# A change to a kernel

A Trainium2 kernel in raw Bass for eight cores. Each change is traced through the code before it is run; then its result is given, and at the end why.

## The inputs

From the reference program:

~~~python
D_MODEL = 1024
BATCH = 8
SEQ = 4096
DEPTH = 2
N_MEM = 256
HEAD_DIM = 64
MIX_HEADS = 12
MIX_WIDTH = MIX_HEADS * HEAD_DIM
MEM_HEADS = 4
MEM_WIDTH = MEM_HEADS * HEAD_DIM
CAT_WIDTH = MIX_WIDTH + MEM_WIDTH
D_FF = 2816
CONV_WIDTH = 4
LRU_C = 8.0
BLOCK_Q = 128
NORM_EPS = 1e-6
F32 = jnp.float32
kernel_name = "hybrid_rglru_fox_macaron_memxattn"
def setup_inputs(seed: int = 0) -> dict:
    key = jax.random.key(seed)
    ks = iter(jax.random.split(key, 40))
    n_lru = (DEPTH + 1) // 2
    n_fox = DEPTH // 2
    def nrm(shape, fan_in):
        return jax.random.normal(next(ks), shape, F32) * (fan_in ** -0.5)
    def gain(shape):
        return 1.0 + 0.1 * jax.random.normal(next(ks), shape, F32)
    def small(shape, s=0.1):
        return s * jax.random.normal(next(ks), shape, F32)
    x = jax.random.normal(next(ks), (BATCH, SEQ, D_MODEL), F32)
    mem = jax.random.normal(next(ks), (BATCH, N_MEM, D_MODEL), F32)
    u = jax.random.uniform(next(ks), (n_lru, MIX_WIDTH), F32, minval=0.9, maxval=0.999)
    a0 = u ** (1.0 / LRU_C)
    lru_lambda = jnp.log(a0) - jnp.log1p(-a0)
    return {
        "x": x,
        "mem": mem,
        "mem_norm_g": gain((D_MODEL,)),
        "mem_w_kv": nrm((D_MODEL, 2 * MEM_WIDTH), D_MODEL),
        "mem_k_norm_g": gain((HEAD_DIM,)),
        "ffn1_norm_g": gain((DEPTH, D_MODEL)),
        "ffn1_w_in": nrm((DEPTH, D_MODEL, 2 * D_FF), D_MODEL),
        "ffn1_w_out": nrm((DEPTH, D_FF, D_MODEL), D_FF),
        "mix_norm_g": gain((DEPTH, D_MODEL)),
        "mix_w_out": nrm((DEPTH, CAT_WIDTH, D_MODEL), CAT_WIDTH),
        "memq_norm_g": gain((DEPTH, HEAD_DIM)),
        "ffn2_norm_g": gain((DEPTH, D_MODEL)),
        "ffn2_w_in": nrm((DEPTH, D_MODEL, 2 * D_FF), D_MODEL),
        "ffn2_w_out": nrm((DEPTH, D_FF, D_MODEL), D_FF),
        "lru_w_in": nrm((n_lru, D_MODEL, 2 * MIX_WIDTH + MEM_WIDTH), D_MODEL),
        "lru_conv_w": nrm((n_lru, CONV_WIDTH, MIX_WIDTH), CONV_WIDTH),
        "lru_conv_b": small((n_lru, MIX_WIDTH), 0.01),
        "lru_w_rg": nrm((n_lru, MIX_HEADS, HEAD_DIM, HEAD_DIM), HEAD_DIM),
        "lru_b_rg": small((n_lru, MIX_WIDTH)),
        "lru_w_ig": nrm((n_lru, MIX_HEADS, HEAD_DIM, HEAD_DIM), HEAD_DIM),
        "lru_b_ig": small((n_lru, MIX_WIDTH)),
        "lru_lambda": lru_lambda,
        "fox_w_in": nrm((n_fox, D_MODEL, 3 * MIX_WIDTH + MIX_HEADS + MEM_WIDTH), D_MODEL),
        "fox_b_f": jax.random.uniform(next(ks), (n_fox, MIX_HEADS), F32, minval=1.0, maxval=6.0),
        "fox_q_norm_g": gain((n_fox, HEAD_DIM)),
        "fox_k_norm_g": gain((n_fox, HEAD_DIM)),
    }
~~~

## The kernel

This version passes the check below. Parts that the changes do not touch are left out, as marked.

~~~python
import contextlib
import itertools
import numpy as np
import concourse.bass as bass
import concourse.mybir as mybir
from concourse.bass_utils import run_bass_kernel_spmd
F32 = mybir.dt.float32
BF16 = mybir.dt.bfloat16
AF = mybir.ActivationFunctionType
ALU = mybir.AluOpType
D = 1024
S = 4096
DFF = 2816
NMEM = 256
HD = 64
MIXW = 768
KC = D // 128
FC = DFF // 128
EPS = 1e-6
S_TILES = S // 512
TT = 512
HALF = 0.5
class Buf:
    __slots__ = ("ap", "lw", "rd", "name", "al", "n")
    def __init__(self, ap, name=""):
        self.ap = ap if isinstance(ap, bass.AP) else ap[:]
        self.lw = None
        self.rd = {}
        self.name = name
        self.al = ()
class Q:
    def __init__(self, name, sem, is_pe=False):
        self.name = name
        self.sem = sem
        self.is_pe = is_pe
        self.count = 0
        self.prog = []
        self.waited = {}
        self.dma_sems = []
        self.dma_vals = []
        self.dma_toks = []
        self.dma_next = 0
        self.t = 0.0
LAT = 0.12
class FW:
    def __init__(self, nc, stack, n_dma_sems):
# ... lines 47 to 50 left out
        for name, is_pe in (("pe", True), ("act", False), ("dve", False), ("pool", False), ("sp", False)):
            sem = stack.enter_context(nc.semaphore(f"prog_{name}"))
            self.q[name] = Q(name, sem, is_pe)
        for name, n in n_dma_sems.items():
            q = self.q[name]
            for i in range(n):
                q.dma_sems.append(stack.enter_context(nc.semaphore(f"dma_{name}_{i}")))
                q.dma_vals.append(0)
                q.dma_toks.append(None)
    def _tokens(self, reads, writes):
        for b in reads:
            if b.lw is not None:
# ... lines 63 to 66 left out
        for b in writes:
# ... lines 68 to 70 left out
            for o in b.al:
                if o.lw is not None:
                    yield o.lw
                yield from o.rd.values()
    def ready(self, reads, writes):
        t = 0.0
        for tok in self._tokens(reads, writes):
            if tok[3] > t:
                t = tok[3]
        return t + LAT
    def _deps(self, q, reads, writes, extra=()):
        deps = {}
        t = 0.0
# ... lines 84 to 89 left out
        for k, (sem, val, owner, _) in deps.items():
# ... lines 91 to 96 left out
        return t
    def op(self, qname, fn, reads=(), writes=(), signal=True, cost=0.3):
        q = self.q[qname]
        t = self._deps(q, reads, writes)
        q.t = max(q.t, t) + cost
        if signal:
            q.count += 1
            tok = (q.sem, q.count, q, q.t)
        else:
            tok = (q.sem, q.count + 1, q, q.t)
        q.prog.append(("op", fn, signal))
        for b in writes:
            b.lw = tok
            b.rd = {}
        for b in reads:
            b.rd[q.name] = tok
    def dma(self, qname, out_ap, in_ap, reads=(), writes=(), nbytes=0):
        q = self.q[qname]
        i = q.dma_next
        q.dma_next = (i + 1) % len(q.dma_sems)
        sem = q.dma_sems[i]
        cur = q.dma_vals[i]
        extra = [q.dma_toks[i]] if cur > 0 else []
        t = self._deps(q, reads, writes, extra)
        q.t = max(q.t, t) + 0.06
        self.dma_free = max(self.dma_free, q.t) + nbytes / 250e3
        q.dma_vals[i] = cur + 16
        tok = (sem, cur + 16, None, self.dma_free + 2.0)
        q.dma_toks[i] = tok
        q.prog.append(("dma", out_ap, in_ap, sem))
        for b in writes:
            b.lw = tok
            b.rd = {}
        for b in reads:
            b.rd[("dma", id(sem))] = tok
    def finish(self):
        for name in ("sp", "act", "pool"):
            q = self.q[name]
            for sem, val in zip(q.dma_sems, q.dma_vals):
                if val > 0 and q.waited.get(id(sem), 0) < val:
                    q.prog.append(("wait", sem, val))
    def replay(self, qname, eng):
        q = self.q[qname]
        for item in q.prog:
            if item[0] == "wait":
                eng.wait_ge(item[1], item[2])
            elif item[0] == "op":
                inst = item[1](eng)
                if item[2]:
                    inst.then_inc(q.sem, 1)
            else:
                eng.dma_start(out=item[1], in_=item[2]).then_inc(item[3], 16)
class Ring:
    def __init__(self, bufs):
        self.bufs = bufs
        self.i = 0
        self.held = None
        self.pend = []
    def next(self):
        while True:
            b = self.bufs[self.i]
            self.i = (self.i + 1) % len(self.bufs)
            if b is not self.held:
                return b
WT_ELEMS = 2048
def weight_specs():
    sp = []
    for L in range(2):
        for nm, src_in, src_out in (("f1", "ffn1_w_in", "ffn1_w_out"), ("f2", "ffn2_w_in", "ffn2_w_out")):
            for g in range(DFF // 256):
                sp.append(((nm + "i", L, "g", g), src_in, L, g * 256, 256, 0, 8))
                sp.append(((nm + "i", L, "u", g), src_in, L, DFF + g * 256, 256, 0, 8))
            for oc in range(8):
                sp.append(((nm + "o", L, oc, 0), src_out, L, oc * 128, 128, 0, 11))
                sp.append(((nm + "o", L, oc, 1), src_out, L, oc * 128, 128, 11, 11))
        for g in range(4):
            sp.append((("mo", L, g), "mix_w_out", L, g * 256, 256, 0, 8))
    for g in range(7):
        sp.append((("mi", 0, g), "lru_w_in", 0, g * 256, 256, 0, 8))
    for g in range(6):
        sp.append((("mi", 1, g), "fox_w_in", 0, g * 256, 256, 0, 8))
    for g in range(3):
        sp.append((("mv", g), "fox_w_in", 0, 1536 + g * 256, 256, 0, 8))
    sp.append((("mf",), "fox_w_in", 0, 2304, 12, 0, 8))
    sp.append((("mq",), "fox_w_in", 0, 2316, 256, 0, 8))
    for g in range(2):
        sp.append((("kv", g), "mem_w_kv", None, g * 256, 256, 0, 8))
    sp.append((("gates",), None, None, 0, 128, 0, 12))
    return sp
def pack_weights(inp):
    sp = weight_specs()
    out = np.zeros((len(sp), 128, WT_ELEMS), np.float32)
    for i, (key, src, L, c0, ncols, k0, nk) in enumerate(sp):
        if key[0] == "gates":
            for c in range(6):
                for j, nm in ((0, "lru_w_rg"), (1, "lru_w_ig")):
                    blk = inp[nm][0]
                    o = (2 * c + j) * 128
                    out[i, 0:64, o:o + 64] = blk[2 * c]
                    out[i, 64:128, o + 64:o + 128] = blk[2 * c + 1]
            continue
        W = inp[src]
        if L is not None:
            W = W[L]
        Wr = W.reshape(W.shape[0] // 128, 128, W.shape[1])
        t = Wr[k0:k0 + nk, :, c0:c0 + ncols]
        out[i, :, :nk * ncols] = np.transpose(t, (1, 0, 2)).reshape(128, nk * ncols)
    return out
def vec_cols():
    cols = {}
    n = 0
    for L in range(2):
        for nm in ("ffn1_norm_g", "mix_norm_g", "ffn2_norm_g"):
            cols[(nm, L)] = n
            n += 8
    for nm, w in (("mem_norm_g", 8), ("mem_k_norm_g", 1), (("memq_norm_g", 0), 1), (("memq_norm_g", 1), 1),
                  ("conv_w", 24), ("conv_b", 6), ("b_rg", 6), ("b_ig", 6), ("lam", 6), ("b_f", 1),
                  ("fox_q_g", 1), ("fox_k_g", 1)):
        cols[nm] = n
        n += w
    cols["_n"] = n
    return cols
def pack_vecs(inp):
    cols = vec_cols()
    v = np.zeros((128, cols["_n"]), np.float32)
    def fm(a):
        return a.reshape(-1, 128).T
    for L in range(2):
        for nm in ("ffn1_norm_g", "mix_norm_g", "ffn2_norm_g"):
            v[:, cols[(nm, L)]:cols[(nm, L)] + 8] = fm(inp[nm][L])
    v[:, cols["mem_norm_g"]:cols["mem_norm_g"] + 8] = fm(inp["mem_norm_g"])
    rep = lambda a: np.concatenate([a, a])
    v[:, cols["mem_k_norm_g"]] = rep(inp["mem_k_norm_g"])
    for L in range(2):
        v[:, cols[("memq_norm_g", L)]] = rep(inp["memq_norm_g"][L])
    for tap in range(4):
        v[:, cols["conv_w"] + tap * 6: cols["conv_w"] + tap * 6 + 6] = fm(inp["lru_conv_w"][0, tap])
    v[:, cols["conv_b"]:cols["conv_b"] + 6] = fm(inp["lru_conv_b"][0])
    v[:, cols["b_rg"]:cols["b_rg"] + 6] = fm(inp["lru_b_rg"][0])
    v[:, cols["b_ig"]:cols["b_ig"] + 6] = fm(inp["lru_b_ig"][0])
    v[:, cols["lam"]:cols["lam"] + 6] = fm(inp["lru_lambda"][0])
    v[0:12, cols["b_f"]] = inp["fox_b_f"][0]
    v[:, cols["fox_q_g"]] = rep(inp["fox_q_norm_g"][0])
    v[:, cols["fox_k_g"]] = rep(inp["fox_k_norm_g"][0])
    return v
NEG = -240000.0
CB = {"ones": 0, "blk": 128, "ident": 256, "tri": 384, "sel": 512, "_n": 524}
def make_consts():
    cb = np.zeros((128, CB["_n"]), np.float32)
    cb[:, 0:128] = 1.0
    cb[0:64, 128:192] = 1.0
    cb[64:128, 192:256] = 1.0
    cb[:, 256:384] = np.eye(128, dtype=np.float32)
    cb[:, 384:512] = np.where(np.arange(128)[:, None] <= np.arange(128)[None, :], 0.0, NEG)
    for j in range(3):
        for h in range(12):
            cb[32 * j + h, 512 + h] = 1.0
    return {"constb": cb, "ident": np.eye(128, dtype=np.float32)}
def need(rd=(), wr=(), eng="pe"):
    return (eng, rd, wr)
class Prog:
    def __init__(self):
        self.stack = contextlib.ExitStack()
        nc = self.nc = bass.Bass("TRN2", target_bir_lowering=False, dynamic_dma_scratch_size=4096)
        self.fw = FW(nc, self.stack, {"sp": 16, "act": 8, "pool": 8})
        self.vc = vec_cols()
        self.widx = {k[0]: i for i, k in enumerate(weight_specs())}
        self.wspec = {k[0]: k for k in weight_specs()}
        nW = len(self.widx)
        dt = nc.dram_tensor
        self.x_d = dt("x", [8, 128, S], F32, kind="ExternalInput").ap()
        self.mem_d = dt("mem", [8, 128, NMEM], F32, kind="ExternalInput").ap()
        self.wts_d = dt("wts", [nW, 128, WT_ELEMS], F32, kind="ExternalInput").ap()
        self.vecs_d = dt("vecs", [128, self.vc["_n"]], F32, kind="ExternalInput").ap()
        self.constb_d = dt("constb", [128, CB["_n"]], F32, kind="ExternalInput").ap()
        self.ident_d = dt("ident", [128, 128], F32, kind="ExternalInput").ap()
        self.out_d = dt("out", [8, 128, S], F32, kind="ExternalOutput").ap()
        self.kc_d = dt("kcache", [6, 128, S], BF16, kind="Internal").ap()
        self.vc_d = dt("vcache", [6, 128, S // 128, 192], BF16, kind="Internal").ap()
        self.wbf_d = dt("wbf16", [nW, 128, WT_ELEMS], BF16, kind="Internal").ap()
        self.wconv = {}
        self.kc_bufs = {}
        self.vc_bufs = {}
        self._alloc()
        self._consts()
        self._run()
        self.fw.finish()
        self._emit()
    def sb(self, name, shape, dtype):
        return self.stack.enter_context(self.nc.sbuf_tensor("sb_" + name, shape, dtype))
    def bufs(self, name, n, shape, dtype):
        return [Buf(self.sb(f"{name}{i}", shape, dtype), f"{name}{i}") for i in range(n)]
    def _arena(self, plans):
        size = max(sum(-(-w // 32) * 32 for *_, w in p) for p in plans)
        self.sb("slab", [128, size // 4], F32)
        base = self.nc.sbuf_base - size
        placed = []
        for p in plans:
            off = base
            for name, shape, dtype, w in p:
                t = self.nc.alloc_sbuf_tensor_at("sb_" + name, shape, dtype, offset=off)
                placed.append((name, Buf(t, name), off, off + w))
                off += -(-w // 32) * 32
        for name, b, lo, hi in placed:
            b.al = tuple(o for _, o, l2, h2 in placed if o is not b and l2 < hi and lo < h2)
        return {name: b for name, b, _, _ in placed}
    def _alloc(self):
        nc = self.nc
        sb = self.sb
        B = Buf
        self.ident = B(sb("ident", [128, 128], F32))
        self.constb = B(sb("constb", [128, CB["_n"]], BF16))
        self.ones12 = B(sb("ones12", [128, 128], F32))
        self.vecs = B(sb("vecs", [128, self.vc["_n"]], F32))
        self.cL = B(sb("cL", [128, 24], F32))
        self.misc = B(sb("misc", [128, 8], F32))
        self.h = []
        for i in range(3):
            t = sb(f"hT{i}_", [128, 8, TT], F32)
            self.h.append([B(t[:, k, :], f"h{i}_{k}") for k in range(8)])
            self.h[-1][0].n = t
        self.ht = [hh[0].n for hh in self.h]
        self.rstd = self.bufs("rstd", 3, [128, TT], F32)
        self.xnF = []
        for i in range(2):
            xn = sb(f"xnF{i}_", [128, 8, TT], BF16)
            self.xnF.append([B(xn[:, k, :], f"xnF{i}_{k}") for k in range(8)])
        act = sb("act", [128, FC, TT], BF16)
        self.act = [B(act[:, k, :], f"act{k}") for k in range(FC)]
        cat = sb("cat", [128, 8, TT], BF16)
        self.cat = [B(cat[:, k, :], f"cat{k}") for k in range(8)]
        self.wF = Ring(self.bufs("wF", 5, [128, WT_ELEMS], BF16))
        self.wM = Ring(self.bufs("wM", 3, [128, WT_ELEMS], BF16))
        self.fth = Ring(self.bufs("fth", 3, [128, TT], F32))
        self.fsq = Ring(self.bufs("fsq", 2, [128, TT], BF16))
        self.msq = Ring(self.bufs("msq", 3, [128, TT], BF16))
        self.mrs = Ring(self.bufs("mrs", 2, [128, TT], F32))
        self.mkT = B(sb("mkT", [128, 2, NMEM], BF16), "mkT")
        self.mv = B(sb("mv", [128, 4, 192], BF16), "mv")
        self.hstate = self.bufs("hstate", 6, [128, 1], F32)
        self.tail = self.bufs("tail", 6, [128, 4], F32)
        self.cumT = B(sb("cumT", [128, 2], F32), "cumT")
        self.bias = B(sb("bias", [128, S // 128, 12], F32), "bias")
        qmn = sb("qmn", [128, 2, TT], BF16)
        self.qmn = [B(qmn[:, c, :], f"qmn{c}") for c in range(2)]
        self.pr = Ring(self.bufs("p", 6, [128, TT], BF16))
        xn = [(f"xnM{k}", [128, TT], BF16, 1024) for k in range(8)]
        lru = xn + [(f"xbr{c}", [128, TT + 4], F32, 4 * (TT + 4)) for c in range(6)]
        lru += [(f"lt{i}", [128, TT], F32, 2048) for i in range(12)]
        lru += [(f"xcb{i}", [128, TT], BF16, 1024) for i in range(6)]
        lru += [(f"gu{i}", [128, TT], F32, 2048) for i in range(3)]
        fox = [(f"osc{i}", [128, TT], F32, 2048) for i in range(2)]
        fox += [(f"cq{i}", [128, TT], F32, 2048) for i in range(2)]
        fox += [(f"kst{i}", [128, 1024], BF16, 2048) for i in range(3)]
        fox += [(f"vst{i}", [128, 8, 192], BF16, 3072) for i in range(3)]
        fox += [("vtok", [128, 6, 4, 192], BF16, 9216)]
        fox += [(f"qT{c}", [128, TT], BF16, 1024) for c in range(6)]
        fox += [(f"kT{c}", [128, TT], BF16, 1024) for c in range(6)]
        fox += [(f"eq{i}", [128, TT], F32, 2048) for i in range(2)]
        fox += [(f"tm{i}", [128, TT], F32, 2048) for i in range(3)]
        fox += [("cum", [128, TT], F32, 2048), ("chl", [128, TT], BF16, 1024)]
        a = self._arena([lru, fox])
        self.a = a
        self.xnM = [a[f"xnM{k}"] for k in range(8)]
        ring = lambda nm, n: Ring([a[f"{nm}{i}"] for i in range(n)])
        self.lt = [a[f"lt{i}"] for i in range(12)]
        self.xcb = [a[f"xcb{c}"] for c in range(6)]
        self.gu = ring("gu", 3)
        self.kst = ring("kst", 3)
        self.vst = ring("vst", 3)
        self.tm = ring("tm", 3)
        ps = [Buf(self.stack.enter_context(nc.psum_tensor(f"ps{i}", [128, 512], F32)), f"ps{i}") for i in range(8)]
        self.pF = Ring(ps[0:3])
        self.pS = Ring(ps[3:6])
        self.pO = Ring(ps[6:8])
    def vcol(self, key, off=0, p1=128):
        c = self.vc[key] + off
        return self.vecs.ap[0:p1, c:c + 1]
    def cb(self, nm, w=128):
        return self.constb.ap[:, CB[nm]:CB[nm] + w]
    def wtile(self, key, ring):
        fw = self.fw
        _, src, L, c0, ncols, k0, nk = self.wspec[key]
        n = nk * ncols
        idx = self.widx[key]
        wb = ring.next()
        if key in self.wconv:
            self.write_back(ring, 0)
            db = self.wconv[key]
            fw.dma("sp", wb.ap[:, 0:n], db.ap, (db,), (wb,), 256 * n)
        else:
            fw.dma("pool", wb.ap[:, 0:n], self.wts_d[idx, :, 0:n], (), (wb,), 512 * n)
            if key[0] != "kv":
                db = Buf(self.wbf_d[idx, :, 0:n], "wd")
                self.wconv[key] = db
                ring.pend.append((db, wb, n))
            self.write_back(ring, 2)
        return wb, wb.ap[:, 0:n].rearrange("p (k n) -> p k n", k=nk)
    def write_back(self, ring, keep):
        while len(ring.pend) > keep:
            db, wb, n = ring.pend.pop(0)
            self.fw.dma("sp", db.ap, wb.ap[:, 0:n], (wb,), (db,), 256 * n)
    def mm(self, ps, out_ap, lhsT, rhs, start, stop, rd, signal=None, cost=None):
        if cost is None:
            n = 1
            for d in out_ap.shape[1:]:
                n *= d
            cost = n / 2400.0 + 0.003
        self.fw.op("pe", lambda e: e.matmul(out_ap, lhsT, rhs, start=start, stop=stop), rd, [ps],
                   stop if signal is None else signal, cost)
    SETS = {"Tanh": ("A",), "Exp": ("A", "B"), "Ln": ("B",), "Sqrt": ("C",)}
    def actf(self, name, func, out_b, in_b, out_ap=None, in_ap=None, more=(), **kw):
        o = out_b.ap if out_ap is None else out_ap
        i = in_b.ap if in_ap is None else in_ap
        fw = self.fw
        sets = self.SETS.get(name, ())
        cost = 0.1 + i.shape[-1] / 1200.0 + 0.093 * sum(isinstance(v, bass.AP) for v in kw.values())
        if sets and fw.act_set not in sets:
            fw.act_set = sets[0]
            cost += 1.3
        fw.op("act", lambda e: e.activation(o, i, func, **kw), (in_b, *more), [out_b], cost=cost)
    def act_(self, func, *a, **kw):
        self.actf({AF.Exp: "Exp", AF.Tanh: "Tanh", AF.Ln: "Ln", AF.Sqrt: "Sqrt"}.get(func, ""), func, *a, **kw)
    def tt(self, eng, out_b, a_b, b_b, op, out_ap=None, a_ap=None, b_ap=None):
        o = out_b.ap if out_ap is None else out_ap
        a = a_b.ap if a_ap is None else a_ap
        b = b_b.ap if b_ap is None else b_ap
        n = o.shape[-1]
        self.fw.op(eng, lambda e: e.tensor_tensor(o, a, b, op), (a_b, b_b), [out_b],
                   cost=(n + 100) / 960.0 if eng == "dve" else 0.3 + n / 460.0)
    def ts(self, eng, out_b, in_b, s1, s2, op0, op1, out_ap=None, in_ap=None, more=()):
        o = out_b.ap if out_ap is None else out_ap
        i = in_b.ap if in_ap is None else in_ap
        if op1 is None:
            fn = lambda e: e.tensor_scalar(o, i, s1, None, op0)
        else:
            fn = lambda e: e.tensor_scalar(o, i, s1, s2, op0, op1)
        self.fw.op(eng, fn, (in_b, *more), [out_b], cost=(o.shape[-1] + 100) / 960.0)
    def stt(self, out_b, in0_b, scalar, in1_b, op0, op1, out_ap=None, in0_ap=None, in1_ap=None, more=()):
        o = out_b.ap if out_ap is None else out_ap
        a = in0_b.ap if in0_ap is None else in0_ap
        b = in1_b.ap if in1_ap is None else in1_ap
        self.fw.op("dve", lambda e: e.scalar_tensor_tensor(o, a, scalar, b, op0, op1), (in0_b, in1_b, *more),
                   [out_b], cost=(o.shape[-1] + (100 if isinstance(scalar, float) else 180)) / 960.0)
    def copy(self, eng, out_b, in_b, out_ap=None, in_ap=None):
        o = out_b.ap if out_ap is None else out_ap
        i = in_b.ap if in_ap is None else in_ap
        if eng == "act":
            fn = lambda e: e.copy(o, i)
        else:
            fn = lambda e: e.tensor_copy(o, i)
        n = o.shape[-1]
        cost = {"act": 0.1 + n / 1200.0, "dve": (n + 100) / 960.0, "pool": 0.3 + n / 900.0}[eng]
        self.fw.op(eng, fn, [in_b], [out_b], cost=cost)
    def rstd_from(self, ps, out_b, width, n=TT):
        self.act_(AF.Ln, out_b, ps, out_ap=out_b.ap[:, 0:n], in_ap=ps.ap[:, 0:n], bias=self.misc.ap[:, 0:1],
                  scale=1.0 / width, more=(self.misc,))
        self.act_(AF.Exp, out_b, out_b, out_ap=out_b.ap[:, 0:n], in_ap=out_b.ap[:, 0:n], scale=-0.5)
    def ssq(self, src, sqring, ps, k, n=TT):
        sq = sqring.next()
        self.act_(AF.Square, sq, src, out_ap=sq.ap[:, 0:n], in_ap=src.ap[:, 0:n])
        def add():
            yield need((sq,), (ps,) if k == 0 else ())
            self.mm(ps, ps.ap[:, 0:n], self.cb("ones"), sq.ap[:, 0:n], k == 0, k == 7, (sq, self.constb), True)
        return add()
    def norm_apply(self, src, gkey, rstd, dst, n=TT):
        for k in range(8):
            yield need((src[k], rstd), (dst[k],), "dve")
            self.stt(dst[k], src[k], self.vcol(gkey, k), rstd, ALU.mult, ALU.mult, out_ap=dst[k].ap[:, 0:n],
                     in0_ap=src[k].ap[:, 0:n], in1_ap=rstd.ap[:, 0:n], more=(self.vecs,))
    def headnorms(self, items, n=TT):
        sqs = []
        for ps, *_ in items:
            sq = self.msq.next()
            self.act_(AF.Square, sq, ps, out_ap=sq.ap[:, 0:n], in_ap=ps.ap[:, 0:n])
            sqs.append(sq)
        pns = []
        for sq in sqs:
            pn = self.pO.next()
            yield need((sq,), (pn,))
            self.mm(pn, pn.ap[:, 0:n], self.cb("blk"), sq.ap[:, 0:n], True, True, (sq, self.constb))
            pns.append(pn)
        rs = []
        for pn in pns:
            r = self.mrs.next()
            self.act_(AF.Ln, r, pn, out_ap=r.ap[:, 0:n], in_ap=pn.ap[:, 0:n], bias=self.misc.ap[:, 0:1],
                      scale=1.0 / HD, more=(self.misc,))
            rs.append(r)
        for r in rs:
            self.act_(AF.Exp, r, r, out_ap=r.ap[:, 0:n], in_ap=r.ap[:, 0:n], scale=-0.5)
        for (ps, gkey, out_b, out_ap), r in zip(items, rs):
            self.stt(out_b, ps, self.vcol(gkey), r, ALU.mult, ALU.mult, out_ap=out_ap, in0_ap=ps.ap[:, 0:n],
                     in1_ap=r.ap[:, 0:n], more=(self.vecs,))
    def load_x(self, t):
        i = t % 3
        self.fw.dma("sp", self.ht[i][:], self.x_d[:, :, t * TT:(t + 1) * TT].rearrange("k p s -> p k s"),
                    (), self.h[i], 4 * 128 * 8 * TT)
    def pre(self, task, dst):
        _, t, L, nm, mode = task
        h = self.h[t % 3]
        rstd = self.rstd[t % 3]
        if mode == "first":
            ps = self.pS.held = self.pS.next()
            for k in range(8):
                self.act_(AF.Square, dst[k], h[k])
                if k % 2:
                    yield need((dst[k],), (ps,) if k == 1 else ())
                    for kk in (k - 1, k):
                        self.mm(ps, ps.ap, self.cb("ones"), dst[kk].ap, kk == 0, kk == 7, (dst[kk], self.constb), True)
            self.pS.held = None
            self.rstd_from(ps, rstd, D)
        yield from self.norm_apply(h, ("ffn1_norm_g" if nm == "f1" else "ffn2_norm_g", L), rstd, dst)
    def ffn(self, task, xn, nxt, then=None):
        name, t, L, nm, mode = task
        h = self.h[t % 3]
        for g in range(DFF // 256):
            wg_b, wg = self.wtile((nm + "i", L, "g", g), self.wF)
            wu_b, wu = self.wtile((nm + "i", L, "u", g), self.wF)
            for fc in range(2):
                f = g * 2 + fc
                sl = slice(fc * 128, (fc + 1) * 128)
                pg = self.pF.next()
                pu = self.pF.next()
                for wb, w, p in ((wg_b, wg, pg), (wu_b, wu, pu)):
                    yield need((wb, xn[0]), (p,))
                    for k in range(8):
                        if k and k % 4 == 0:
                            yield need()
                        self.mm(p, p.ap, w[:, k, sl], xn[k].ap, k == 0, k == 7, (wb, xn[k]))
                    if p is pg:
                        th = self.fth.next()
                        self.act_(AF.Tanh, th, pg, scale=0.5)
                        self.stt(th, th, 1.0, pg, ALU.add, ALU.mult)
                    else:
                        self.tt("dve", self.act[f], th, pu, ALU.mult)
                    if self.left is not None:
                        left, self.left = self.left, None
# ... lines 534 to 541 left out
        prep = None
        for oc in range(8):
            py = py_ring.next()
            for half in range(2):
                wb, w = self.wtile((nm + "o", L, oc, half), self.wF)
                yield need((wb, self.act[half * 11 + 10]), (py,))
                for k in range(11):
                    if k and k % 4 == 0:
                        yield need()
                    kk = half * 11 + k
                    self.mm(py, py.ap, w[:, k, :], self.act[kk].ap, kk == 0, kk == FC - 1, (wb, self.act[kk]))
                if half == 1 and late is not None:
                    yield from late
# ... lines 555 to 571 left out
        def end():
            if late is not None:
                yield from late
                self.rstd_from(pss, self.rstd[t % 3], D)
            self.done.add(name)
# ... lines 577 to 579 left out
        _, _, L, nm, mode = tasks[0]
# ... lines 581 to 647 left out
        def end():
            if mode != "last":
                while late:
                    yield from late.pop(0)
                for i in range(2):
                    self.rstd_from(pss[i], self.rstd[tasks[i][1] % 3], D)
                self.pS.held = None
            for task in tasks:
                self.done.add(task[0])
# ... lines 657 to 671 left out
        before = {"C1": "B", "C2": "C1", "E": "D"}
# ... lines 673 to 677 left out
        def pre(job, side):
            for i, t in enumerate(job[1:]):
                yield from self.pre(((job[0], t), t) + kinds[job[0]], self.xnF[side + i])
# ... lines 681 to 700 left out
            def nxt():
                if j + 1 == len(jobs):
                    return ()
                job2 = jobs[j + 1]
                if job2[0] in before and any((before[job2[0]], t) not in self.done for t in job2[1:]):
                    return None
                if job2 == ("A", 3) or job2[0] == "A" and self.pS.held is not None:
                    return None
                return pre(job2, side2)
# ... lines 710 to 727 left out
        for kind, t in order:
# ... lines 729 to 731 left out
    def proj(self, wb, w, sl, n0=0):
        ps = self.pS.next()
        yield need((wb, *self.xnM), (ps,))
        for k in range(8):
            self.mm(ps, ps.ap, w[:, k, sl], self.xnM[k].ap, k == 0, k == 7, (wb, self.xnM[k]))
        return ps
    def memory(self):
        fw = self.fw
# ... lines 740 to 742 left out
        ps = self.pO.next()
# ... lines 744 to 751 left out
        items = []
# ... lines 753 to 770 left out
    def finalize(self, c, s0, s1):
        rec = self.mrs.next()
        self.act_(AF.Ln, rec, s0, out_ap=rec.ap[0:64, :], in_ap=s0.ap[64:128, :])
        self.act_(AF.Ln, rec, s1, out_ap=rec.ap[64:128, :], in_ap=s1.ap[0:64, :])
        self.act_(AF.Exp, rec, rec, scale=-1.0)
        for s, p in ((s0, slice(0, 64)), (s1, slice(64, 128))):
            self.tt("dve", self.cat[c], s, rec, ALU.mult, out_ap=self.cat[c].ap[p, :], a_ap=s.ap[p, :],
                    b_ap=rec.ap[p, :])
    LAP = 2
    def pairs(self, steps, banks):
        pend = []
        n = len(steps)
        for j in range(n + self.LAP):
            if j < n:
                pend.append((yield from steps[j][0]()))
            if j >= self.LAP:
                i = j - self.LAP
                yield need(pend[i], banks if i == 0 else ())
                steps[i][1](pend[i], i == 0, i == n - 1)
# ... lines 790 to 808 left out
                def values(p, first, last, nch=nch, c=c, banks=banks):
                    for h2 in range(2):
                        self.mm(banks[h2], banks[h2].ap, self.mv.ap[:, 2 * nch + c, 64 * h2:64 * h2 + 128],
                                p[h2].ap, first, last, (self.mv, p[h2]), True)
# ... lines 813 to 815 left out
    def out_proj(self, t, L):
# ... lines 817 to 833 left out
        self.rstd_from(pss, self.rstd[t % 3], D)
    def lru(self, t):
        fw = self.fw
        a = self.a
# ... lines 838 to 843 left out
        def conv(c):
            acc[c] = self.lt[c]
            self.ts("dve", acc[c], xbr[c], self.vcol("conv_w", c), self.vcol("conv_b", c), ALU.mult, ALU.add,
                    in_ap=xbr[c].ap[:, 0:TT], more=(self.vecs,))
            for tap in range(1, 4):
                yield need((), (), "dve")
                self.stt(acc[c], xbr[c], self.vcol("conv_w", tap * 6 + c), acc[c], ALU.mult, ALU.add,
                         in0_ap=xbr[c].ap[:, tap:tap + TT], more=(self.vecs,))
            xcb[c] = self.xcb[c]
            self.copy("act", xcb[c], acc[c])
# ... lines 854 to 862 left out
        wb, w = self.wtile(("mi", 0, 6), self.wM)
        items = []
# ... lines 865 to 870 left out
        def gelu(g):
            wb, w = self.wtile(("mi", 0, g), self.wM)
            for fc in range(2):
                c = 2 * g + fc - 6
                ps = yield from self.proj(wb, w, sl[fc])
                u = self.gu.next()
                self.act_(AF.Square, u, ps)
                self.ts("dve", u, u, 0.044715, 1.0, ALU.mult, ALU.add)
                self.tt("dve", u, u, ps, ALU.mult)
                self.act_(AF.Tanh, u, u, scale=0.7978845608028654)
                self.stt(self.cat[c], u, 1.0, ps, ALU.add, ALU.mult)
        tr, ti, m = {}, {}, {}
        tr_ap = [xbr[c].ap[:, 0:TT] for c in range(6)]
        for half in range(2):
# ... lines 885 to 901 left out
            for c in cs:
                self.act_(AF.Sqrt, m[c], m[c], scale=-0.0625, bias=self.misc.ap[:, 1:2], more=(self.misc,))
            for c in cs:
                yield need((ti[c], m[c]), (), "dve")
                self.tt("dve", ti[c], ti[c], m[c], ALU.mult)
                hst = self.hstate[c]
                fw.op("dve", lambda e, o=acc[c], x0=tr_ap[c], x1=ti[c], hst=hst: e.tensor_tensor_scan(
                    o.ap, x0, x1.ap, hst.ap, ALU.mult, ALU.add), (tr[c], ti[c], hst), [acc[c]], cost=1.25)
                self.copy("pool", hst, acc[c], in_ap=acc[c].ap[:, TT - 1:TT])
                yield need((acc[c],), (), "dve")
                self.tt("dve", self.cat[c], acc[c], self.cat[c], ALU.mult)
        yield from self.out_proj(t, 0)
    def forget(self, t):
        fw = self.fw
        a = self.a
        cum, cr, cmid, chl = a["cum"], self.tm.next(), self.msq.next(), a["chl"]
        p = slice(0, 12)
        if t > 0:
            dg = self.mrs.next()
            self.ts("dve", dg, self.ident, self.cumT.ap[p, 0:1], None, ALU.mult, None, out_ap=dg.ap[p, 0:12],
                    in_ap=self.ident.ap[p, 0:12], more=(self.cumT,))
            pb = self.pO.next()
            yield need((dg,), (pb,))
            self.mm(pb, pb.ap[:, 0:12], self.ones12.ap[p, 0:128], dg.ap[p, 0:12], True, True, (dg, self.ones12))
            o = self.bias.ap[:, 0:4 * t, :]
            b = pb.ap[:, 0:12].unsqueeze(1).broadcast_to([128, 4 * t, 12])
            fw.op("dve", lambda e: e.tensor_tensor(o, o, b, ALU.add), (self.bias, pb), [self.bias],
                  cost=0.15 + t * 0.05)
        wb, w = self.wtile(("mf",), self.wM)
        ps = self.pS.next()
        yield need((wb, *self.xnM), (ps,))
        for k in range(8):
            self.mm(ps, ps.ap[p, :], w[:, k, 0:12], self.xnM[k].ap, k == 0, k == 7, (wb, self.xnM[k]))
        lf = self.mrs.next()
        self.act_(AF.Exp, lf, ps, out_ap=lf.ap[p, :], in_ap=ps.ap[p, :], scale=-1.0, bias=self.misc.ap[p, 2:3],
                  more=(self.misc,))
        self.act_(AF.Ln, lf, lf, out_ap=lf.ap[p, :], in_ap=lf.ap[p, :], bias=self.ones12.ap[p, 0:1],
                  more=(self.ones12,))
        fw.op("dve", lambda e: e.tensor_tensor_scan(cum.ap[p, :], self.ones12.ap[p, 0:1].broadcast_to([12, TT]), lf.ap[p, :], 0.0, ALU.mult,
                                                     ALU.subtract), (lf, self.ones12), [cum], cost=1.1)
        self.copy("pool", self.cumT, cum, out_ap=self.cumT.ap[p, 0:1], in_ap=cum.ap[p, TT - 1:TT])
        fw.op("dve", lambda e: e.memset(chl.ap[0:96, :], 0.0), writes=[chl], cost=0.6)
        self.copy("dve", chl, cum, out_ap=chl.ap[0:12, :], in_ap=cum.ap[p, :])
        self.tt("dve", cr, cum, chl, ALU.subtract, out_ap=cr.ap[p, :], a_ap=cum.ap[p, :], b_ap=chl.ap[0:12, :])
        self.copy("dve", cmid, cr, out_ap=cmid.ap[p, :], in_ap=cr.ap[p, :])
        self.copy("act", chl, cmid, out_ap=chl.ap[32:44, :], in_ap=cmid.ap[p, :])
        self.tt("dve", chl, cr, cmid, ALU.subtract, out_ap=chl.ap[64:76, :], a_ap=cr.ap[p, :], b_ap=cmid.ap[p, :])
        for tc in range(4):
            tp = self.pS.next()
            yield need((cum,), (tp,))
            fw.op("pe", lambda e, tp=tp, tc=tc: e.transpose(tp.ap[:, 0:12], cum.ap[p, tc * 128:(tc + 1) * 128],
                                                           self.ident.ap[p, 0:12]),
                  (cum, self.ident), [tp], cost=0.1)
            self.ts("dve", self.bias, tp, -1.0, None, ALU.mult, None, out_ap=self.bias.ap[:, 4 * t + tc, :],
                    in_ap=tp.ap[:, 0:12])
    def fox(self, t):
        fw = self.fw
        a = self.a
        sl = (slice(0, 128), slice(128, 256))
        yield from self.norm_apply(self.h[t % 3], ("mix_norm_g", 1), self.rstd[t % 3], self.xnM)
        vtok = a["vtok"]
        fw.op("pool", lambda e: e.memset(vtok.ap[:, :, :, 64:128], 1.0), writes=[vtok], cost=1.5)
        yield from self.forget(t)
        for g in range(6):
            wb, w = self.wtile(("mi", 1, g), self.wM)
            items = []
            for fc in range(2):
                oc = 2 * g + fc
                ps = yield from self.proj(wb, w, sl[fc])
                out = a[f"qT{oc}"] if oc < 6 else a[f"kT{oc - 6}"]
                items.append((ps, "fox_q_g" if oc < 6 else "fox_k_g", out, out.ap))
            yield from self.headnorms(items)
        for c in range(6):
            kb = Buf(self.kc_d[c, :, t * TT:(t + 1) * TT], f"kc{c}_{t}")
            self.kc_bufs[(c, t)] = kb
        for g in range(3):
            wb, w = self.wtile(("mv", g), self.wM)
            for tc in range(4):
                ps = self.pS.next()
                yield need((wb,), (ps,))
                for k in range(8):
                    self.mm(ps, ps.ap[:, 0:256], self.xnM[k].ap[:, tc * 128:(tc + 1) * 128], w[:, k, :], k == 0,
                            k == 7, (wb, self.xnM[k]))
                pv = ps.ap[:, 0:256].rearrange("p (c h d) -> p c h d", c=2, h=2)
                for h2 in range(2):
                    self.copy("act" if h2 else "dve", vtok, ps, in_ap=pv[:, :, h2, :],
                              out_ap=vtok.ap[:, 2 * g:2 * g + 2, tc, 128 * h2:128 * h2 + 64])
        wb, w = self.wtile(("mq",), self.wM)
        items = []
        for c in range(2):
            ps = yield from self.proj(wb, w, sl[c])
            items.append((ps, ("memq_norm_g", 1), self.qmn[c], self.qmn[c].ap))
        yield from self.headnorms(items)
        if t + 1 < S_TILES:
            for c in range(6):
                kb = self.kc_bufs[(c, t)]
                fw.dma("act", kb.ap, a[f"kT{c}"].ap, (a[f"kT{c}"],), (kb,), 2 * 128 * TT)
            for c in range(6):
                vb = Buf(self.vc_d[c, :, 4 * t:4 * t + 4, :], f"vc{c}_{t}")
                self.vc_bufs[(c, t)] = vb
                fw.dma("act", vb.ap, vtok.ap[:, c], (vtok,), (vb,), 3 * 128 * TT)
        yield from self.cross(1)
        chl = a["chl"]
        def prep(c):
            for h2 in range(2):
                i = h2
                pb = self.pS.next()
                yield need((chl,), (pb,))
                h = 2 * c + h2
                sel = self.constb.ap[0:96, CB["sel"] + h:CB["sel"] + h + 1].broadcast_to([96, 128])
                self.mm(pb, pb.ap, sel, chl.ap[0:96, :], True, True, (chl, self.constb))
                if t > 0:
                    self.act_(AF.Exp, a[f"eq{i}"], pb)
                self.copy("act", a[f"cq{i}"], pb)
        def load(c, kb0, wk):
            kbuf = self.kst.next()
            vbuf = self.vst.next()
            tiles = range(kb0 // TT, (kb0 + wk) // TT)
            fw.dma("sp", kbuf.ap[:, 0:wk], self.kc_d[c, :, kb0:kb0 + wk], [self.kc_bufs[(c, i)] for i in tiles],
                   [kbuf], 256 * wk)
            fw.dma("sp", vbuf.ap[:, 0:wk // 128, :], self.vc_d[c, :, kb0 // 128:(kb0 + wk) // 128, :],
                   [self.vc_bufs[(c, i)] for i in tiles], [vbuf], 384 * wk)
            return kbuf, vbuf
        kv = {}
        def off_steps(c, banks):
            steps = []
            for kc in range(4 * t):
                def scores(kc=kc):
# ... lines 1030 to 1033 left out
                    k8 = kc % 8
                    ss = (self.pS.next(), self.pS.next())
                    q = a[f"qT{c}"]
                    yield need((kbuf, q), ss)
                    for h2 in range(2):
                        b = slice(64 * h2, 64 * h2 + 64)
                        self.mm(ss[h2], ss[h2].ap, kbuf.ap[b, k8 * 128:(k8 + 1) * 128], q.ap[b, :], True, True,
                                (kbuf, q), cost=0.21 if h2 == 0 else 0.02)
                    out = []
                    for h2 in range(2):
                        p = self.pr.next()
                        self.act_(AF.Exp, p, ss[h2], scale=0.125,
                                  bias=self.bias.ap[:, kc, 2 * c + h2:2 * c + h2 + 1], more=(self.bias,))
                        out.append(p)
                    return out
                def values(p, first, last, kc=kc):
                    _, vbuf = kv[(c, kc // 8 * 1024)]
                    for h2 in range(2):
                        self.mm(banks[h2], banks[h2].ap, vbuf.ap[:, kc % 8, 64 * h2:64 * h2 + 128],
                                p[h2].ap, first, last, (vbuf, p[h2]), True)
                steps.append((scores, values))
# ... lines 1055 to 1081 left out
                def values(p, first, last, d=d, q0=q0):
                    for h2 in range(2):
                        self.mm(banks[h2], banks[h2].ap[:, q0:TT],
                                vtok.ap[:, c, d, 64 * h2:64 * h2 + 128], p[h2].ap[:, q0:TT], first,
                                last, (vtok, p[h2]), True)
# ... lines 1087 to 1108 left out
        fw = self.fw
# ... lines 1110 to 1119 left out
        self.act_(AF.Exp, t, self.vecs, out_ap=t.ap[:, 0:6], in_ap=self.vecs.ap[:, v["lam"]:v["lam"] + 6], scale=-1.0)
        self.act_(AF.Ln, t, t, out_ap=t.ap[:, 0:6], in_ap=t.ap[:, 0:6], bias=self.ones12.ap[:, 0:1],
                  more=(self.ones12,))
# ... lines 1123 to 1131 left out
        fw = self.fw
# ... lines 1133 to 1138 left out
        def advance(i):
            wait[i] = next(streams[i], None)
            live[i] = wait[i] is not None
        def when(i):
            if not live[i]:
                return None
            if wait[i][0] == "dep":
                if wait[i][1] not in self.done:
                    return None
                advance(i)
                return when(i)
            eng, rd, wr = wait[i]
            return max(fw.ready(rd, wr), 0.0 if eng == "pe" else fw.q[eng].t)
# ... lines 1152 to 1167 left out
        fw = self.fw
        with nc.Block() as block:
            @block.tensor
            def _(e):
                fw.replay("pe", e)
            @block.scalar
            def _(e):
                fw.replay("act", e)
            @block.vector
            def _(e):
                fw.replay("dve", e)
            @block.gpsimd
            def _(e):
                fw.replay("pool", e)
            @block.sync
            def _(e):
                fw.replay("sp", e)
        self.stack.close()
_CACHE = {}
def host_inputs(inp):
    c = make_consts()
    return {"wts": pack_weights(inp), "vecs": pack_vecs(inp), "constb": c["constb"], "ident": c["ident"]}
def feature_major(a):
    return np.ascontiguousarray(a.T.reshape(8, 128, a.shape[0]), dtype=np.float32)
# ... lines 1192 to 1205 left out
    return np.ascontiguousarray(np.stack(outs, axis=0))
~~~

## The check

Each version is built for the chip and then run in the instruction-level simulator with its race detector on. The run must end, and the outputs must be finite and agree with the reference within bounds. A version can fail by a data race, a semaphore race, a deadlock, NaN or inf, wrong values, a read of memory that it has not written, or a refusal by the build. The simulator fills memory that was never written with NaN and refuses most reads of bytes that still belong to an earlier tile.

## Change 1, to the kernel above

~~~diff
--- before.py
+++ after.py
@@ -182,11 +182,18 @@
     for g in range(2):
         sp.append((("kv", g), "mem_w_kv", None, g * 256, 256, 0, 8))
     sp.append((("gates",), None, None, 0, 128, 0, 12))
+    sp.append((("spread",), None, None, 0, 128, 0, 12))
     return sp
 def pack_weights(inp):
     sp = weight_specs()
     out = np.zeros((len(sp), 128, WT_ELEMS), np.float32)
     for i, (key, src, L, c0, ncols, k0, nk) in enumerate(sp):
+        if key[0] == "spread":
+            for oc in range(12):
+                for r in (2 * oc, 32 + 2 * oc):
+                    out[i, r, oc * 128:oc * 128 + 64] = 1.0
+                    out[i, r + 1, oc * 128 + 64:oc * 128 + 128] = 1.0
+            continue
         if key[0] == "gates":
             for c in range(6):
                 for j, nm in ((0, "lru_w_rg"), (1, "lru_w_ig")):
@@ -240,7 +247,7 @@
     v[:, cols["fox_k_g"]] = rep(inp["fox_k_norm_g"][0])
     return v
 NEG = -240000.0
-CB = {"ones": 0, "blk": 128, "ident": 256, "tri": 384, "sel": 512, "_n": 524}
+CB = {"ones": 0, "blk": 128, "ident": 256, "tri": 384, "sel": 512, "row": 524, "_n": 570}
 def make_consts():
     cb = np.zeros((128, CB["_n"]), np.float32)
     cb[:, 0:128] = 1.0
@@ -251,6 +258,8 @@
     for j in range(3):
         for h in range(12):
             cb[32 * j + h, 512 + h] = 1.0
+    cb[0:64, CB["row"] + 22] = 1.0
+    cb[64:128, CB["row"] + 23] = 1.0
     return {"constb": cb, "ident": np.eye(128, dtype=np.float32)}
 def need(rd=(), wr=(), eng="pe"):
     return (eng, rd, wr)
@@ -294,6 +303,9 @@
         for p in plans:
             off = base
             for name, shape, dtype, w in p:
+                if shape is None:
+                    off += w
+                    continue
                 t = self.nc.alloc_sbuf_tensor_at("sb_" + name, shape, dtype, offset=off)
                 placed.append((name, Buf(t, name), off, off + w))
                 off += -(-w // 32) * 32
@@ -347,15 +359,17 @@
         lru += [(f"gu{i}", [128, TT], F32, 2048) for i in range(3)]
         fox = [(f"osc{i}", [128, TT], F32, 2048) for i in range(2)]
         fox += [(f"cq{i}", [128, TT], F32, 2048) for i in range(2)]
-        fox += [(f"kst{i}", [128, 1024], BF16, 2048) for i in range(3)]
-        fox += [(f"vst{i}", [128, 8, 192], BF16, 3072) for i in range(3)]
         fox += [("vtok", [128, 6, 4, 192], BF16, 9216)]
         fox += [(f"qT{c}", [128, TT], BF16, 1024) for c in range(6)]
         fox += [(f"kT{c}", [128, TT], BF16, 1024) for c in range(6)]
+        fox += [("cum", [128, TT], F32, 2048), ("chl", [128, TT], BF16, 1024), ("rhl", [128, TT], BF16, 1024)]
+        skip = sum(w for *_, w in fox)
+        fox += [(f"kst{i}", [128, 1024], BF16, 2048) for i in range(3)]
+        fox += [(f"vst{i}", [128, 8, 192], BF16, 3072) for i in range(3)]
         fox += [(f"eq{i}", [128, TT], F32, 2048) for i in range(2)]
         fox += [(f"tm{i}", [128, TT], F32, 2048) for i in range(3)]
-        fox += [("cum", [128, TT], F32, 2048), ("chl", [128, TT], BF16, 1024)]
-        a = self._arena([lru, fox])
+        raw = [("", None, None, skip)] + [(f"raw{i}", [128, TT], F32, 2048) for i in range(12)]
+        a = self._arena([lru, fox, raw])
         self.a = a
         self.xnM = [a[f"xnM{k}"] for k in range(8)]
         ring = lambda nm, n: Ring([a[f"{nm}{i}"] for i in range(n)])
@@ -487,6 +501,10 @@
         for (ps, gkey, out_b, out_ap), r in zip(items, rs):
             self.stt(out_b, ps, self.vcol(gkey), r, ALU.mult, ALU.mult, out_ap=out_ap, in0_ap=ps.ap[:, 0:n],
                      in1_ap=r.ap[:, 0:n], more=(self.vecs,))
+    def head_squares(self, rows, sq, oc):
+        yield need((sq,), (rows,) if oc == 0 else ())
+        i = CB["row"] + 22 - 2 * oc
+        self.mm(rows, rows.ap[0:24, :], self.constb.ap[:, i:i + 24], sq.ap, oc == 0, oc == 11, (sq, self.constb), True)
     def load_x(self, t):
         i = t % 3
         self.fw.dma("sp", self.ht[i][:], self.x_d[:, :, t * TT:(t + 1) * TT].rearrange("k p s -> p k s"),
@@ -962,15 +980,29 @@
         vtok = a["vtok"]
         fw.op("pool", lambda e: e.memset(vtok.ap[:, :, :, 64:128], 1.0), writes=[vtok], cost=1.5)
         yield from self.forget(t)
+        rows = self.pO.next()
+        raw = [a[f"raw{i}"] for i in range(12)]
+        add = None
         for g in range(6):
             wb, w = self.wtile(("mi", 1, g), self.wM)
-            items = []
             for fc in range(2):
                 oc = 2 * g + fc
                 ps = yield from self.proj(wb, w, sl[fc])
-                out = a[f"qT{oc}"] if oc < 6 else a[f"kT{oc - 6}"]
-                items.append((ps, "fox_q_g" if oc < 6 else "fox_k_g", out, out.ap))
-            yield from self.headnorms(items)
+                sq = self.msq.next()
+                self.act_(AF.Square, sq, ps)
+                self.copy("dve", raw[oc], ps)
+                if add is not None:
+                    yield from add
+                add = self.head_squares(rows, sq, oc)
+        yield from add
+        rr, rhl = self.mrs.next(), a["rhl"]
+        p24 = slice(0, 24)
+        self.act_(AF.Ln, rr, rows, out_ap=rr.ap[p24, :], in_ap=rows.ap[p24, :], bias=self.misc.ap[p24, 0:1],
+                  scale=1.0 / HD, more=(self.misc,))
+        self.act_(AF.Exp, rr, rr, out_ap=rr.ap[p24, :], in_ap=rr.ap[p24, :], scale=-0.5)
+        fw.op("dve", lambda e: e.memset(rhl.ap[0:64, :], 0.0), writes=[rhl], cost=0.4)
+        self.copy("dve", rhl, rr, out_ap=rhl.ap[p24, :], in_ap=rr.ap[p24, :])
+        self.tt("dve", rhl, rr, rhl, ALU.subtract, out_ap=rhl.ap[32:56, :], a_ap=rr.ap[p24, :], b_ap=rhl.ap[p24, :])
         for c in range(6):
             kb = Buf(self.kc_d[c, :, t * TT:(t + 1) * TT], f"kc{c}_{t}")
             self.kc_bufs[(c, t)] = kb
@@ -986,6 +1018,14 @@
                 for h2 in range(2):
                     self.copy("act" if h2 else "dve", vtok, ps, in_ap=pv[:, :, h2, :],
                               out_ap=vtok.ap[:, 2 * g:2 * g + 2, tc, 128 * h2:128 * h2 + 64])
+        wb, w = self.wtile(("spread",), self.wM)
+        for oc in (0, 6, 1, 7, 2, 8, 3, 9, 4, 10, 5, 11):
+            ps = self.pS.next()
+            yield need((wb, rhl), (ps,))
+            self.mm(ps, ps.ap, w[0:64, oc, :], rhl.ap[0:64, :], True, True, (wb, rhl))
+            out = a[f"qT{oc}"] if oc < 6 else a[f"kT{oc - 6}"]
+            self.stt(out, raw[oc], self.vcol("fox_q_g" if oc < 6 else "fox_k_g"), ps, ALU.mult, ALU.mult,
+                     more=(self.vecs,))
         wb, w = self.wtile(("mq",), self.wM)
         items = []
         for c in range(2):
~~~

### Trace

1. The diff, in order.
- `weight_specs` adds `("spread",)`, 12x128 = 1536 columns. `pack_weights` fills rows 2oc, 2oc+1, 32+2oc and 33+2oc.
- `CB` gains "row" at 524, and `_n` goes from 524 to 570. `constb` sets columns 546 and 547.
- `_arena` accepts a placeholder with shape None.
- The fox plan is reordered and gains `rhl` (1024 bytes). A third plan holds 12 `raw` buffers of 2048 bytes after `skip`.
- `head_squares` is a 24-row accumulation in a `pO` bank.
- The q/k loop squares and copies each `ps`, then Ln/Exp run on 24 rows and `rhl` takes high and low parts.
- A spread matmul plus `stt` writes `qT`/`kT`.

2. Is the selector window right? `i = CB["row"] + 22 - 2 * oc` gives 546 at oc=0, 534 at oc=6 and 524 at oc=11. Column 546 lands at output row 2oc and 547 at 2oc+1. The widest window is 546:570, ending exactly at `_n`. Rows 0 to 23 receive one head each, and `oc == 0, oc == 11` open and close one group. Every matmul writes the same 24 rows and 512 columns, one 2 KiB bank, so the written bits behave as one group.

3. Is the spread right? For oc=0 rows 0 and 32 carry 1.0 to output columns 0:64, and rows 1 and 33 to 64:128. For oc=11 they are rows 22, 54 and 23, 55. `memset(rhl.ap[0:64, :], 0.0)` precedes both part writes, so rows 24:32 and 56:64 hold zeros. The packed weight is zero there too. The product is high plus low of rstd, which keeps precision well beyond plain bf16.

4. Engine legality. The `tt` reads `rr` and `rhl` from partition 0 and writes 32:56, as `forget` writes 64:76 from partition 0. The `stt` has `raw` in SBUF and only `ps` in PSUM, within the one-PSUM-tensor limit. The matmul contracts 64 rows, both operands starting at 0. These close.

5. Arena offsets. osc 4096, cq to 8192, vtok to 17408, qT to 23552, kT to 29696, cum to 31744, chl to 32768, rhl to 33792. `skip` is 33792, a multiple of 32. kst ends at 39936, vst at 49152, eq at 53248 and tm at 59392. raw0 is at 33792:35840, raw6 at 46080:48128, raw11 at 56320:58368. No raw buffer touches qT, kT, cum, chl, rhl or vtok. osc and cq share bytes with xnM, but the projections use xnM before `prep` writes cq.

6. Can a `kst` load land on a live `raw`? `b.al` is built over all three plans, and `for o in b.al:` yields the alias's last write and readers for a write. A kst load is issued after the twelve `stt` operations, so it waits for those readers. `cr` in a tm slot is read inside `forget` before any raw write. These close.

7. Ring lifetimes. `rows` holds one `pO` bank. No other `pO.next()` occurs in this stream before the Ln reads it. `add` lags by one oc and `msq` has three slots, so sq0 is consumed before slot 0 returns. `rr` is read before the two `mrs` slots recycle. The spread tile follows `ring.pend.append` and `write_back(ring, 2)` at t=0, and later trips read `wconv`.

8. Two engines on one bank: `self.act_(AF.Square, sq, ps)` on ACT and `self.copy("dve", raw[oc], ps)` both read `ps` and write different buffers. Nothing printed links them. In `headnorms` the DVE read of ps followed the square through `pn` and `r`. The vtok copies are linked by both writing `vtok`. The Trainium skill's PSUM page counts ACT-read against DVE-read of one bank and quadrant as a collision. Part of `_tokens` is left out, so whether reads are chained cannot be read off. This stays a possible fault of kind B, met only at run time.

9. Space. The slab's old maximum was fox at 58368 (lru is 57536). It is now 59392. constb goes from 1048 to 1140 bytes. The SBUF page gives 224 KiB = 229376 per partition less the descriptor scratch, here `dynamic_dma_scratch_size=4096`, leaving 225280.

10. Sum of the printed tensors, in bytes.
- ident 512, constb 1140, ones12 512, vecs 110x4 = 440, cL 96, misc 32: 2732.
- h 49152 (51884), rstd 6144 (58028), xnF 16384 (74412), act 22528 (96940), cat 8192 (105132).
- wF 20480 (125612), wM 12288 (137900), fth 6144 (144044), fsq 2048 (146092), msq 3072 (149164), mrs 4096 (153260).
- mkT 1024, mv 1536 (155820), hstate 24, tail 96, cumT 8 (155948).
- bias 1536, qmn 2048, p 6144 (165676), slab 59392 (225068).
The bare sum leaves 212 bytes.

11. The bare sum assumes no rounding. `_arena` rounds every width with `-(-w // 32) * 32`, the grain it works in. At that grain constb is 1152 (+12), vecs 448 (+8), hstate 192 (+168), tail 192 (+96) and cumT 32 (+24), 308 in all. The total becomes 225376, which is 96 over 225280. The version before, at the same grain, has constb 1056 and slab 58368: 224256, with exactly 1024 to spare. `rhl` alone takes all of that, and the wider constb adds 96 more. Rounding of plain `sbuf_tensor` allocations is not printed, so the overflow is likely rather than certain.

12. Weighing. Values, indices, aliases and rings close by steps 2 to 7. Two places remain: the allocation, over by 96 bytes at a 32-byte grain and met at build, and the unordered ACT and DVE reads of one PSUM bank, met only later. The build comes first, so the forecast is that the slab does not fit. If allocations are packed without rounding, the version fits by 212 bytes and may well pass. The riskiest access would then be the paired read of `ps`.

Verdict before the run: the build refuses it (chance of passing: 39 in 100).

### Result

The version was refused by the build.

~~~text
AssertionError: ran out of SBUF while allocating tensor sb_slab (dt.float32[128, 14848]); need 59392B, have 59136B (base=170208, top=229344)
  line 289, in __init__: self._alloc()
  line 372, in _alloc: a = self._arena([lru, fox, raw])
  line 300, in _arena: self.sb("slab", [128, size // 4], F32)
  line 295, in sb: return self.stack.enter_context(self.nc.sbuf_tensor("sb_" + name, shape, dtype))
~~~

## Trying a fix

Step 11 found it: `sb_slab` needs 59392 bytes per partition and 59136 remain, 256 short. Its ceiling was 160 bytes too generous. Moving `rhl` behind the `raw` buffers leaves both plans at 58368, because `rhl` then shares bytes with `tm2`, idle while `rhl` is live.

~~~diff
--- before.py
+++ after.py
@@ -363,5 +363,5 @@
         fox += [(f"qT{c}", [128, TT], BF16, 1024) for c in range(6)]
         fox += [(f"kT{c}", [128, TT], BF16, 1024) for c in range(6)]
-        fox += [("cum", [128, TT], F32, 2048), ("chl", [128, TT], BF16, 1024), ("rhl", [128, TT], BF16, 1024)]
+        fox += [("cum", [128, TT], F32, 2048), ("chl", [128, TT], BF16, 1024)]
         skip = sum(w for *_, w in fox)
         fox += [(f"kst{i}", [128, 1024], BF16, 2048) for i in range(3)]
@@ -370,4 +370,5 @@
         fox += [(f"tm{i}", [128, TT], F32, 2048) for i in range(3)]
         raw = [("", None, None, skip)] + [(f"raw{i}", [128, TT], F32, 2048) for i in range(12)]
+        raw += [("rhl", [128, TT], BF16, 1024)]
         a = self._arena([lru, fox, raw])
         self.a = a
~~~

`skip` becomes 32768, `raw11` ends at 57344 and `rhl` at 58368, so the slab leaves 768 of 59136 bytes. `rhl` now overlaps `tm2` and the tail of `gu2`. `b.al` lists both, and the spread matmuls are issued before later `tm` writes, so those wait. The unordered ACT and DVE reads of `ps` from step 8 remain, a chip hazard that the check may or may not report. A pass is likely. Chance of passing: 80 in 100.

The patched version failed with a data race.

~~~text
PsumBankConflict: PSUM bank conflict (core 0): DVE READ(ps3) and the earlier Activation READ(ps3) both use PSUM bank 3, partitions 0-31, and nothing orders them: the earlier instruction is Activation instruction #546 and engine DVE is only synchronized with Activation instructions through #545. Two engines may not access one 2048-byte PSUM bank within the same 32-partition quadrant at the same time, reads included and whether or not their bytes overlap (here partitions 0-127 on Activation and 0-127 on DVE): the bank is one single-ported RAM per partition and the hardware does not arbitrate. On trn2 the NEFF runs to completion and NRT reports TRAINIUM_NC_ERROR_TYPE_PSUM_COLLISION (NRT_EXEC_COMPLETED_WITH_ERR, code 1004), a colliding read can return corrupted data and a colliding Activation or DVE write is mostly dropped; measured for every pairing of a PE write, an Activation read or write and a DVE read or write in one block, clean across quadrants and across banks. Order the two with a semaphore wait, or put them on different banks. (neuron-cc's scheduler fences such pairs, in a pas
~~~

### A second try, on top of the first

The first fault is gone: the slab fits. The PSUM collision of step 8, hidden by the refusal, now shows; the message is cut at its end. DVE READ(ps3) is `self.copy("dve", raw[oc], ps)`, and the Activation read, instruction #546, is likely `self.act_(AF.Square, sq, ps)`. Both wait for the projection, but they write different buffers, so neither supplies the other a token and DVE has synchronized only through #545. The change set this off by replacing the `headnorms` order, in which DVE read `ps` only after the square had passed through `pn` and `r`. A repair must order the pair or leave one reader. Copying first and squaring `raw[oc]` leaves DVE alone on the bank. Other new PSUM reads need no mending: `rows` is read only by ACT, the spread `ps` only by DVE.

~~~diff
--- before.py
+++ after.py
@@ -991,6 +991,6 @@
                 ps = yield from self.proj(wb, w, sl[fc])
                 sq = self.msq.next()
-                self.act_(AF.Square, sq, ps)
                 self.copy("dve", raw[oc], ps)
+                self.act_(AF.Square, sq, raw[oc])
                 if add is not None:
                     yield from add
~~~

DVE is now the only reader of each q/k `ps`. The square waits for the copy through `raw[oc]`'s last write, and the next PE write to the bank waits for the copy. `raw[oc]` is an F32 copy, so the square's input keeps its values, and the later `stt` also only reads it. No buffer is added, so space is unchanged. A further fault hidden behind this one is the remaining risk; a pass is likely. Chance of passing: 87 in 100.

The patched version passed the check.

The run confirms the patch in the simulator (it was not run on a chip), and it cures both faults: the slab fits, and one engine reads each q/k `ps`. That no token links the two reads rested on left-out lines of `_tokens`; the collision report bears it out.

## Why change 1 failed

The allocator decides the space: what is already placed plus the largest plan of the slab must stay under its top. Before the change 864 bytes were spare; `rhl` and the wider `constb` ask for 1120.

The second rule is the PSUM page's: two engines may not read one bank and quadrant unordered. A semaphore wait has to order them. This kernel makes such waits from data dependencies, and two reads of one `Buf` gave none.

On a chip. The build refuses this version, so no program exists and nothing reaches a chip.

The trace in hindsight. The forecast was right. Step 11 decided it, with rounding marked as a guess that the message now supports: the grained sum 165984 plus 4096 of scratch plus 128 gives 170208. That 128, and the 32 by which the top lies under 229376, are in no printed line.

Step 9, "leaving 225280": with the scratch and the unprinted 128 taken from the top, 225120 remains (229344 - 4096 - 128), and 225376 - 225120 = 256.

Step 10, "The bare sum leaves 212 bytes": against 225120 it leaves 52.

Step 11, "96 over 225280": the shortfall is 256. "exactly 1024 to spare": 864. "`rhl` alone takes all of that": it exceeds it by 160, and `constb` makes 256.

Step 12, "over by 96 bytes": 256. "fits by 212 bytes and may well pass": the same room would leave 52, and a version that fits still fails on the paired read of `ps`, as the first try showed.

Step 8 was right to doubt that read, and its open question is settled: the two reads were not chained.

To carry over. When a change adds a buffer to the largest plan of an overlaid slab or widens a resident constant, recount every allocation at the allocator's grain. Treat a bare sum that fits by a few hundred bytes as unsettled, since small tensors round up and reserved bytes may not be printed. A build refusal also hides run-time faults: when two engines access one PSUM bank in the same quadrant, reads included, look for the wait that orders them.
